# A change to a kernel

A Trainium2 kernel in Tile for eight cores. Each change is traced through the code before it is run; then its result is given, and at the end why.

## The inputs

From the reference program:

~~~python
D_MODEL = 1024
BATCH = 1
SEQ = 256
DEPTH = 2
CTX_LEN = 256
GRID_W = 64
HEAD_DIM = 64
N_MOD = 9
D_FF = 2816
EPS = 1e-6
NEG_INF = -1e30
NA_HEADS = 4
NA_WIN_H_MAX = 8
NA_WIN_W = 16
NA_QCB = 16
NA_KCB = 32
NA_WIDTH = NA_HEADS * HEAD_DIM
POOL_WINDOWS = (2, 4, 8, 16)
POOL_GROUPS = 4
POOL_WIDTH = 256
POOL_GC = POOL_WIDTH // POOL_GROUPS
GQA_Q_HEADS = 8
GQA_KV_HEADS = 2
GQA_GROUP = GQA_Q_HEADS // GQA_KV_HEADS
GQA_QB = 128
GQA_Q_WIDTH = GQA_Q_HEADS * HEAD_DIM
GQA_KV_WIDTH = GQA_KV_HEADS * HEAD_DIM
ROPE_THETA = 10000.0
OFF_A_Q = 0
OFF_A_K = OFF_A_Q + NA_WIDTH
OFF_A_V = OFF_A_K + NA_WIDTH
OFF_B_U = OFF_A_V + NA_WIDTH
OFF_C_Q = OFF_B_U + POOL_WIDTH
OFF_C_K = OFF_C_Q + GQA_Q_WIDTH
OFF_C_V = OFF_C_K + GQA_KV_WIDTH
D_IN = OFF_C_V + GQA_KV_WIDTH
D_MIX = NA_WIDTH + POOL_WIDTH + GQA_Q_WIDTH
kernel_name = 'hybrid_na_pool_gqa_macaron_dit'
_drawn_inputs = setup_float32
def setup_float32(seed: int = 0) -> dict:
    key = jax.random.key(0)
    ks = jax.random.split(key, 20)
    nrm = jax.random.normal
    f32 = jnp.float32
    return {
        'x': nrm(ks[0], (BATCH, SEQ, D_MODEL), f32),
        'c': nrm(ks[1], (BATCH, D_MODEL), f32),
        'ctx': nrm(ks[2], (BATCH, CTX_LEN, D_MODEL), f32),
        'c_ctx': nrm(ks[3], (D_MODEL,), f32),
        'w_ada': nrm(ks[4], (DEPTH, D_MODEL, N_MOD * D_MODEL), f32) * D_MODEL ** -0.5,
        'b_ada': nrm(ks[5], (DEPTH, N_MOD * D_MODEL), f32) * 0.02,
        'norm_g': 1.0 + 0.05 * nrm(ks[6], (DEPTH, 3, D_MODEL), f32),
        'ffn1_up': nrm(ks[7], (DEPTH, D_MODEL, 2 * D_FF), f32) * D_MODEL ** -0.5,
        'ffn1_down': nrm(ks[8], (DEPTH, D_FF, D_MODEL), f32) * D_FF ** -0.5,
        'ffn2_up': nrm(ks[9], (DEPTH, D_MODEL, 2 * D_FF), f32) * D_MODEL ** -0.5,
        'ffn2_down': nrm(ks[10], (DEPTH, D_FF, D_MODEL), f32) * D_FF ** -0.5,
        'w_in': nrm(ks[11], (DEPTH, D_MODEL, D_IN), f32) * D_MODEL ** -0.5,
        'w_out': nrm(ks[12], (DEPTH, D_MIX, D_MODEL), f32) * D_MIX ** -0.5,
        'na_rpb': nrm(ks[13], (DEPTH, NA_HEADS, 2 * NA_WIN_H_MAX - 1, 2 * NA_WIN_W - 1), f32) * 0.1,
        'pool_w': nrm(ks[14], (DEPTH, POOL_GROUPS, POOL_GC, POOL_GC), f32) * POOL_GC ** -0.5,
        'pool_scale': 1.0 + 0.1 * nrm(ks[15], (DEPTH, POOL_WIDTH), f32),
        'q_norm_g': 1.0 + 0.05 * nrm(ks[16], (DEPTH, HEAD_DIM), f32),
        'k_norm_g': 1.0 + 0.05 * nrm(ks[17], (DEPTH, HEAD_DIM), f32),
        'final_g': 1.0 + 0.05 * nrm(ks[18], (D_MODEL,), f32),
    }
def setup_float32(seed=0):
    import zlib
    import numpy as np
    out = dict(_drawn_inputs(seed))
    spreads = {}
    factors = {'na_rpb': 8.0, 'q_norm_g': 8.0, 'k_norm_g': 8.0}
    for name, (base, spread) in spreads.items():
        noise = np.random.default_rng([zlib.crc32(name.encode()), seed]).standard_normal(out[name].shape)
        drawn = base * np.exp(spread * noise) if base else spread * noise
        out[name] = __import__('jax').numpy.asarray(drawn.astype(out[name].dtype))
    for name, factor in factors.items():
        out[name] = (out[name] * factor).astype(out[name].dtype)
    return out
def setup_inputs():
    return {k: jnp.asarray(v).astype(jnp.bfloat16) for k, v in setup_float32(0).items()}
~~~

## The kernel

This version passes the check below.

~~~python
import numpy as np
import concourse.bass as bass
from concourse import mybir
BF = mybir.dt.bfloat16
F32 = mybir.dt.float32
FH = mybir.dt.float16
ALU = mybir.AluOpType
ACTF = mybir.ActivationFunctionType
AXX = mybir.AxisListType.X
AX8 = ("core_a", "core_b", "hbm")
AX4 = ("core_a", "core_b")
GROUPS = [list(range(8))]
EPS = 1e-6
def input_shard_spec():
    return {
        "x": (None, None, AX8),
        "ctx": (None, None, AX8),
        "c": (None, AX8),
        "c_ctx": (AX8,),
        "w_ada": (None, AX8, None),
        "norm_g": (None, None, AX8),
        "ffn1_down": (None, AX8, None),
        "ffn2_down": (None, AX8, None),
        "w_in": (None, AX8, None),
        "w_out": (None, None, AX8),
        "na_rpb": (None, AX4, None, None),
        "pool_w": (None, AX4, None, None),
        "pool_scale": (None, AX4),
        "final_g": (AX8,),
    }
def _bf16(a):
    import ml_dtypes
    return np.ascontiguousarray(a, dtype=np.float32).astype(ml_dtypes.bfloat16)
def _tables():
    n, gw, hd = 256, 64, 64
    t = {}
    inv = 10000.0 ** (-np.arange(0, hd // 2, 2, dtype=np.float32) / (hd // 2))
    pos = np.arange(n)
    ar = (pos // gw).astype(np.float32)[:, None] * inv[None]
    ac = (pos % gw).astype(np.float32)[:, None] * inv[None]
    cos = np.concatenate([np.cos(ar), np.cos(ar), np.cos(ac), np.cos(ac)], 1)
    sin = np.concatenate([-np.sin(ar), np.sin(ar), -np.sin(ac), np.sin(ac)], 1)
    t["rope"] = np.ascontiguousarray(
        np.stack([cos, sin]).reshape(2, 2, 128, 64).transpose(2, 0, 1, 3)).astype(np.float32)
    cq = np.arange(64)
    c0 = np.clip(cq - 8, 0, 48)
    kc = np.arange(64)
    valid = (kc[None] >= c0[:, None]) & (kc[None] < c0[:, None] + 16)
    m = np.where(valid, 0.0, -1e30)[::-1]
    m = np.tile(m[None, :, None, :], (2, 1, 4, 1)).reshape(128, 256)
    eye = np.eye(128)
    anti = np.zeros((128, 128))
    for b in range(2):
        for i in range(64):
            anti[b * 64 + 63 - i, b * 64 + i] = 1
    sel = np.zeros((128, 16))
    sel[np.arange(128), np.arange(128) // 8] = 1
    ones = np.ones((128, 128))
    t["cb"] = _bf16(np.concatenate([eye, anti, ones, sel, m], 1))
    pm = np.zeros((8, 128, 2, 128), np.float32)
    for r in range(8):
        w = (2, 4, 8, 16)[r // 2]
        tt = np.arange(n)
        lo = np.clip(tt - w // 2, 0, n)
        hi = np.clip(tt - w // 2 + w, 0, n)
        M = np.zeros((n, n), np.float32)
        for i in range(n):
            M[lo[i]:hi[i], i] = 1.0 / (hi[i] - lo[i])
            M[i, i] -= 1
        hh = 1 - r % 2
        pm[r] = M[:, hh * 128:hh * 128 + 128].reshape(2, 128, 128).transpose(1, 0, 2)
    t["pm"] = pm.astype(np.float16)
    return t
def kernel(tc, ins, outs):
    nc = tc.nc
    out = outs[0]
    T = _tables()
    from contextlib import ExitStack
    es = ExitStack()
    wp = es.enter_context(tc.sbuf_pool(name="wp", bufs=1))
    cp = es.enter_context(tc.sbuf_pool(name="cp", bufs=1))
    wk = es.enter_context(tc.sbuf_pool(name="wk", bufs=2))
    pp = es.enter_context(tc.psum_pool(name="pp", bufs=2))
    def ps(tag="ms", dt=F32):
        return pp.tile([128, 512] if dt == F32 else [128, 1024], dt, name=tag, tag=tag, bufs={"up": 4, "dn": 2, "ms": 2}[tag])
    V, S, G, PE, SY = nc.vector, nc.scalar, nc.gpsimd, nc.tensor, nc.sync
    rope_d = nc.inline_tensor(T["rope"], name="rope_tab")
    cb_d = nc.inline_tensor(T["cb"], name="cb_tab")
    pm_d = nc.inline_tensor(T["pm"], name="pm_tab")
    pid = SY.partition_id()
    pidv = V.partition_id()
    hv = V.snap(pidv % 2)
    myh = hv * 128
    oth = (1 - hv) * 128
    hg = {}
    st = {}
    ar = {}
    oa = {}
    for l in range(2):
        for i in range(3):
            for s in (0, 1):
                if l == 1 and i == 2 and s == 1:
                    continue
                if l == 1:
                    hg[l, i, s] = hg[0, i, s]
                    st[l, i, s] = st[0, i, s]
                    continue
                hg[l, i, s] = cp.tile([128, 8, 258], FH, name=f"hg{l}{i}{s}")
                st[l, i, s] = cp.tile([128, 256], BF, name=f"st{l}{i}{s}")
        for i in (0, 2):
            for s in (0, 1):
                if l == 1 and i == 2 and s == 1:
                    continue
                if l == 1:
                    ar[l, i, s] = ar[0, i, s]
                    continue
                ar[l, i, s] = cp.tile([128, 8, 256], FH, name=f"ar{l}{i}{s}")
        for s in (0, 1):
            if l == 1 and s == 1:
                continue
            if l == 1:
                oa[l, s] = oa[0, s]
                continue
            oa[l, s] = cp.tile([128, 8, 256], FH, name=f"oa{l}{s}")
    mr = [cp.tile([128, 8, n], F32, name=f"mr{j}") for j, n in enumerate((4, 6, 8, 18))]
    sh = [cp.tile([128, 8, 2], FH, name=f"sh{l}") for l in range(2)]
    wi = [cp.tile([128, 8, 448], BF, name=f"wi{l}") for l in range(2)]
    fo = ar[0, 0, 1]
    fs = cp.tile([128, 8, 2], F32, name="fs")
    alldst = list({id(t): t for t in [*hg.values(), *st.values(), *ar.values(), *oa.values(), *mr, *sh, *wi, fo, fs]}.values())
    nsem = len(hg) * 2 + len(ar) + len(oa) + len(mr) + len(sh) + len(wi) + 2
    cc = es.enter_context(tc.collective(
        replica_groups=GROUPS, shared_outs=[t[:] for t in alldst], sems=nsem))
    semi = iter(cc.sems)
    def bcast(dst, src, **kw):
        s_ = next(semi)
        inc = cc.remote_dma_broadcast_einops(dst, src, remote_sem=s_, **kw)
        cc.wait_inc(s_, inc, acquire=[dst])
    paced = []
    WINDOW = 3072
    def wl(out_, in_):
        n = 1
        for q in out_.shape[1:]:
            n *= q
        n *= 4 if out_.dtype == F32 else 2
        i_ = SY.dma_start(out=out_, in_=in_)
        a = n
        for prev, m in reversed(paced):
            a += m
            if a > 2 * WINDOW:
                tc.add_manual_dep(i_.ins, prev.ins.name, mybir.DependencyInfo(mybir.DependencyClass.Sync, mybir.DependencyReason.DATA), reason="pace")
                break
        paced.append((i_, n))
    crow = cp.tile([128, 2], BF, name="crow")
    SY.dma_start(out=crow[:, 0:1], in_=ins["c"][0].unsqueeze(1))
    SY.dma_start(out=crow[:, 1:2], in_=ins["c_ctx"][:].unsqueeze(1))
    wada = [wp.tile([128, 9216], BF, name=f"wada{l}", tag="wada", bufs=1) for l in range(2)]
    SY.dma_start(out=wada[0][:, 0:2048], in_=ins["w_ada"][0, :, 0:2048])
    cb = cp.tile([128, 656], BF, name="cb")
    SY.dma_start(out=cb[:, 0:400], in_=cb_d[:, 0:400])
    eye, anti, ones, sel, msk = cb[:, 0:128], cb[:, 128:256], cb[:, 256:384], cb[:, 384:400], cb[:, 400:656]
    ch = cp.tile([128, 256], FH, name="ch")
    eyeh, onesh = ch[:, 0:128], ch[:, 128:256]
    brow = cp.tile([128, 2, 128], BF, name="brow")
    V.memset(brow[:], 0.0)
    SY.dma_start(out=brow[0:72, :, :], in_=ins["b_ada"][:, :].rearrange("l (m d) -> m l d", d=128))
    grow = cp.tile([128, 128], BF, name="grow")
    V.memset(grow[:], 0.0)
    SY.dma_start(out=grow[0:6, :], in_=ins["norm_g"][:, :, :].rearrange("l i d -> (l i) d"))
    grow2 = cp.tile([128, 128], BF, name="grow2")
    V.memset(grow2[:], 0.0)
    xin = [wk.tile([128, 2, 128], BF, name=f"xin{s}", bufs=1) for s in range(2)]
    for s, nm in ((1, "ctx"), (0, "x")):
        SY.dma_start(out=xin[s][:], in_=ins[nm][0].rearrange("(a p) f -> p a f", p=128))
    V.tensor_copy(eyeh, eye)
    V.tensor_copy(onesh, ones)
    mhalf = cp.tile([128, 1], F32, name="mhalf")
    V.memset(mhalf[:], -0.5)
    up, dn, wo, wraw = {}, {}, {}, {}
    def load_up(l, i):
        t = wp.tile([128, 8, 704], BF, name=f"up{l}{i}", tag="up", bufs=2)
        src = ins["ffn1_up" if i == 0 else "ffn2_up"]
        for k in (0, 2, 4, 6):
            for b in (0, 1):
                wl(t[:, k:k + 2, b * 352:b * 352 + 352],
                   src[l, k * 128:k * 128 + 256, bass.ds(pid * 352 + b * 2816, 352)].rearrange("(k p) f -> p k f", p=128))
        up[l, i] = t
    def load_dn(l, i):
        t = wp.tile([128, 3, 1024], BF, name=f"dn{l}{i}", tag="dn", bufs=2)
        src = ins["ffn1_down" if i == 0 else "ffn2_down"]
        for j in range(2):
            wl(t[:, j, :], src[l, j * 128:j * 128 + 128, :])
        wl(t[0:96, 2, :], src[l, 256:352, :])
        dn[l, i] = t
    def load_win(l):
        wraw[l] = wk.tile([128, 1792], BF, name="wraw", bufs=1)
        wl(wraw[l][:, 0:1024], ins["w_in"][l, :, 0:1024])
        wl(wraw[l][:, 1024:1792], ins["w_in"][l, :, 1024:1792])
    def load_ada(l, a, b, n):
        w = (b - a) // n
        for q in range(n):
            wl(wada[l][:, a + q * w:a + q * w + w], ins["w_ada"][l, :, a + q * w:a + q * w + w])
    def stage_win(l):
        w = wraw[l]
        sg = wk.tile([128, 8, 448], BF, name="wsg", bufs=1)
        S.copy(sg[:, :, 0:64], w[:, 1024:1536].rearrange("p (r c) -> p r c", c=64))
        for j, off in ((1, 1536), (2, 1664)):
            for g in range(2):
                S.copy(sg[:, 4 * g:4 * g + 4, j * 64:j * 64 + 64],
                       w[:, off + g * 64:off + g * 64 + 64].unsqueeze(1).to_broadcast([128, 4, 64]))
        for j, off, sc in ((3, 512, None), (4, 768, None), (5, 0, 0.125), (6, 256, None)):
            src4 = w[:, off:off + 256].rearrange("p (g c) -> p g c", c=64)
            for h_ in range(2):
                dst = sg[:, :, j * 64:j * 64 + 64].rearrange("p (g h) c -> p g h c", h=2)[:, :, h_, :]
                if sc is None:
                    S.copy(dst, src4)
                else:
                    S.activation(out=dst, in_=src4, func=ACTF.Copy, scale=sc)
        bcast(wi[l][:], sg[:], rearrange="R p S f -> S p R f")
    def load_wo(l):
        t = wp.tile([128, 8, 2, 128], BF, name=f"wo{l}", tag="wo", bufs=2)
        src = ins["w_out"]
        wl(t[0:64, :, 0, :], src[l, 512:1024, :].rearrange("(r p) d -> p r d", p=64))
        t2 = t[64:128].rearrange("p (g h) x d -> p g h x d", h=2)
        oas = src[l, 0:256, :].rearrange("(g p) d -> p g d", p=64)
        obs = src[l, 256:512, :].rearrange("(g p) d -> p g d", p=64)
        for h_ in range(2):
            wl(t2[:, :, h_, h_, :], oas)
            wl(t2[:, :, h_, 1 - h_, :], obs)
        wo[l] = t
    def dup_wo(l):
        S.copy(wo[l][0:64, :, 1, :], wo[l][0:64, :, 0, :])
    th = wk.tile([128, 2], F32, name="cth")
    S.activation(out=th[:], in_=crow[:], func=ACTF.Tanh, scale=0.5)
    sc2 = cp.tile([128, 2], F32, name="sc2")
    V.scalar_tensor_tensor(out=sc2[:], in0=th[:], scalar=1.0, in1=crow[:], op0=ALU.add, op1=ALU.mult)
    scb = cp.tile([128, 2], FH, name="scb")
    V.tensor_scalar(out=scb[:], in0=sc2[:], scalar1=0.5, scalar2=None, op0=ALU.mult)
    mod = [cp.tile([128, 9, 2], F32, name=f"mod{l}") for l in range(2)]
    gs = [cp.tile([128, 3, 2], F32, name=f"gs{l}") for l in range(2)]
    ggs = {}
    gT = cp.tile([128, 16], F32, name="gT")
    bT = [cp.tile([128, 72], F32, name=f"bT{l}") for l in range(2)]
    h = [cp.tile([128, 256], F32, name=f"h{s}") for s in range(2)]
    ssend = {}
    for l in range(2):
        for i in range(3):
            for s in range(2):
                if (l, i, s) in hg:
                    ssend[l, i, s] = cp.tile([128, 258], FH, name=f"ss{l}{i}{s}")
                    V.memset(ssend[l, i, s][:, 257:258], 0.0)
    def prep_vecs():
        for l in range(2):
            p_ = ps(dt=BF)
            PE.transpose(p_[:, 0:128], brow[:, l, :], eye)
            V.tensor_copy(bT[l][:], p_[:, 0:72])
        p_ = ps(dt=BF)
        PE.transpose(p_[:, 0:128], grow[:], eye)
        V.tensor_copy(gT[:, 0:6], p_[:, 0:6])
    def prep_vecs2():
        p_ = ps(dt=BF)
        PE.transpose(p_[:, 0:128], grow2[:], eye)
        V.tensor_copy(gT[:, 6:10], p_[:, 6:10])
    def prep_x(s):
        p_ = ps(dt=BF)
        for a in range(2):
            PE.transpose(p_[:, a * 128:a * 128 + 128], xin[s][:, a, :], eye)
        S.copy(h[s][:], p_[:, 0:256])
    def mods(l, m0, m1, dst):
        n = m1 - m0
        p_ = ps("up")
        for m in range(m0, m1):
            for j in range(8):
                ct = m * 8 + j
                o_ = (ct - m0 * 8) * 2
                PE.matmul(p_[:, o_:o_ + 2], lhsT=wada[l][:, ct * 128:ct * 128 + 128], rhs=scb[:], start=True, stop=True)
        snd = wk.tile([128, 8, n * 2], F32, name=f"msnd_{n}", bufs=1)
        for m in range(n):
            V.scalar_tensor_tensor(
                out=snd[:, :, 2 * m:2 * m + 2], in0=bT[l][:, (m0 + m) * 8:(m0 + m) * 8 + 8].unsqueeze(2).to_broadcast([128, 8, 2]),
                scalar=0.125, in1=p_[:, m * 16:m * 16 + 16].rearrange("p (j s) -> p j s", s=2), op0=ALU.mult, op1=ALU.add)
        bcast(dst[:], snd[:], rearrange="R p S f -> S p R f")
        V.tensor_reduce(out=mod[l][:, m0:m1, :].rearrange("p m s -> p (m s)"), in_=dst[:].rearrange("p r f -> p f r"), axis=AXX, op=ALU.add)
    def mod_vecs(l, i):
        for s in range(2):
            V.scalar_tensor_tensor(out=gs[l][:, i, s:s + 1], in0=mod[l][:, 3 * i + 1, s:s + 1], scalar=1.0,
                                   in1=gT[:, l * 3 + i:l * 3 + i + 1], op0=ALU.add, op1=ALU.mult)
            if (l, i, s) in ssend:
                V.tensor_copy(ssend[l, i, s][:, 256:257], mod[l][:, 3 * i, s:s + 1])
    def gate(l, m):
        if m != 5:
            V.tensor_scalar(out=mod[l][:, m, :], in0=mod[l][:, m, :], scalar1=0.25, scalar2=None, op0=ALU.mult)
    nxt = lambda l, i: (l, i + 1) if i < 2 else (l + 1, 0)
    def pre_h(l, i, s):
        l2, i2 = nxt(l, i)
        gg = cp.tile([128, 1], F32, name=f"gg{l}{i}{s}")
        g2 = gs[l2][:, i2, s:s + 1] if l2 < 2 else gT[:, 6:7]
        V.tensor_scalar(out=gg[:], in0=mod[l][:, 3 * i + 2, s:s + 1], scalar1=g2, scalar2=None, op0=ALU.mult)
        hG = wk.tile([128, 256], F32, name=f"hG{s}", bufs=1)
        V.tensor_scalar(out=hG[:], in0=h[s][:], scalar1=g2, scalar2=None, op0=ALU.mult)
        ggs[l, i, s] = (gg, hG)
    def stats(l, i, s):
        sq = wk.tile([128, 256], BF, name="sq")
        S.activation(out=sq[:], in_=h[s][:], func=ACTF.Square)
        p_ = ps()
        PE.matmul(p_[0:16, 0:256], lhsT=sel, rhs=sq[:], start=True, stop=True)
        ss_ = wk.tile([16, 256], BF, name="stsend", bufs=3)
        S.copy(ss_[:], p_[0:16, 0:256])
        bcast(st[l, i, s][:], ss_[:], repeat="R p f -> S (R p) f")
    def upd_h(l, i, s, p_):
        l2, i2 = nxt(l, i)
        gg, hG = ggs[l, i, s]
        if l2 < 2:
            sd = ssend[l2, i2, s]
            V.scalar_tensor_tensor(out=sd[:, 0:256], in0=p_[:, 0:256], scalar=gg[:], in1=hG[:], op0=ALU.mult, op1=ALU.add)
            bcast(hg[l2, i2, s][:], sd[:], repeat="R p f -> S p R f")
        V.scalar_tensor_tensor(out=h[s][:], in0=p_[:, 0:256], scalar=mod[l][:, 3 * i + 2, s:s + 1], in1=h[s][:], op0=ALU.mult, op1=ALU.add)
        if l2 < 2:
            stats(l2, i2, s)
    def first_h(s):
        sd = ssend[0, 0, s]
        V.tensor_scalar(out=sd[:, 0:256], in0=h[s][:], scalar1=gs[0][:, 0, s:s + 1], scalar2=None, op0=ALU.mult)
        bcast(hg[0, 0, s][:], sd[:], repeat="R p f -> S p R f")
    rcs, Rs = {}, {}
    def rstd_col(l, i, s):
        pc = ps()
        for t in range(2):
            PE.matmul(pc[:, t:t + 1], lhsT=st[l, i, s][:, t * 128:t * 128 + 128], rhs=ones[:, 0:1], start=True, stop=True)
        ms = wk.tile([128, 2], F32, name="ms", bufs=2)
        V.tensor_scalar(out=ms[:], in0=pc[:, 0:2], scalar1=1.0 / 1024, scalar2=EPS, op0=ALU.mult, op1=ALU.add)
        rc = wk.tile([128, 2], F32, name="rc", bufs=2)
        G.tensor_tensor(out=rc[:], in0=ms[:], in1=mhalf[:].to_broadcast([128, 2]), op=ALU.pow)
        dg = wk.tile([128, 2, 128], FH, name="dg", bufs=2)
        for t in range(2):
            V.tensor_scalar(out=dg[:, t, :], in0=eyeh, scalar1=rc[:, t:t + 1], scalar2=None, op0=ALU.mult)
        rcs[l, i, s] = (rc, dg)
    def rstd_row(l, i, s):
        rc, dg = rcs[l, i, s]
        p_ = ps()
        PE.matmul(p_[:, 0:256], lhsT=onesh, rhs=dg[:].rearrange("p t c -> p (t c)"), start=True, stop=True)
        R = wk.tile([128, 256], F32, name="Rt", bufs=2)
        S.copy(R[:], p_[:, 0:256])
        Rs[l, i, s] = R
    hids, upst, dnst = {}, {}, {}
    def U(l, i, s, t, part):
        w = 128 if t < 2 else 96
        x_ = hg[l, i, s]
        W = up[l, i]
        if t == 0 and part == 0:
            hids[l, i, s] = wk.tile([128, 3, 256], FH, name="hid", bufs=2)
        p_ = ps("up")
        off = 352 * part + t * 128
        for k in range(8):
            PE.matmul(p_[0:w, 0:257], lhsT=W[:, k, off:off + w], rhs=x_[:, k, 0:257], start=(k == 0), stop=(k == 7))
        upst[l, i, s, t, part] = p_
    def E(l, i, s, t):
        w = 128 if t < 2 else 96
        pa, pb = upst[l, i, s, t, 0], upst[l, i, s, t, 1]
        R = Rs[l, i, s]
        hid = hids[l, i, s]
        za = wk.tile([128, 256], FH, name="za")
        zb = wk.tile([128, 256], FH, name="zb")
        zc = wk.tile([128, 256], FH, name="zc")
        th = wk.tile([128, 256], FH, name="th")
        ww = wk.tile([128, 256], FH, name="ww")
        ba = wk.tile([128, 1], F32, name="ba", bufs=3)
        V.tensor_copy(ba[0:w], pa[0:w, 256:257])
        V.tensor_tensor(out=za[0:w], in0=pa[0:w, 0:256], in1=R[0:w], op=ALU.mult)
        S.activation(out=zc[0:w], in_=za[0:w], func=ACTF.Identity, bias=ba[0:w])
        S.activation(out=th[0:w], in_=zc[0:w], func=ACTF.Tanh, scale=0.5)
        V.tensor_tensor(out=zb[0:w], in0=pb[0:w, 0:256], in1=R[0:w], op=ALU.mult)
        V.scalar_tensor_tensor(out=ww[0:w], in0=zb[0:w], scalar=pb[0:w, 256:257], in1=zc[0:w], op0=ALU.add, op1=ALU.mult)
        V.scalar_tensor_tensor(out=hid[0:w, t, :], in0=th[0:w], scalar=1.0, in1=ww[0:w], op0=ALU.add, op1=ALU.mult)
    def U0(l, i, s):
        U(l, i, s, 0, 0)
        rstd_col(l, i, s)
        U(l, i, s, 0, 1)
    def U1(l, i, s):
        U(l, i, s, 1, 0)
        rstd_row(l, i, s)
        E(l, i, s, 0)
        U(l, i, s, 1, 1)
        E(l, i, s, 1)
    def U2(l, i, s):
        U(l, i, s, 2, 0)
        U(l, i, s, 2, 1)
        E(l, i, s, 2)
    def dmm(l, i, s, p_, j, t):
        w = 128 if t < 2 else 96
        o_ = (j % 2) * 256
        PE.matmul(p_[:, o_:o_ + 256], lhsT=dn[l, i][0:w, t, j * 128:j * 128 + 128], rhs=hids[l, i, s][0:w, t, :],
                  start=(t == 0 and j % 2 == 0), stop=(t == 2), skip_group_check=True)
    def D1(l, i, s):
        pl = [ps("dn"), ps("dn")]
        dnst[l, i, s] = pl
        for t in range(2):
            for j in range(4):
                dmm(l, i, s, pl[j // 2], j, t)
    def D2(l, i, s):
        pl = dnst[l, i, s]
        sd = wk.tile([128, 8, 256], FH, name="arsend", tag="arsend", bufs=2)
        def ev(b, p_):
            (S.copy if b % 2 == 0 else V.tensor_copy)(sd[:, 2 * b:2 * b + 2, :].rearrange("p j f -> p (j f)"), p_[:])
        for j in range(4):
            dmm(l, i, s, pl[j // 2], j, 2)
            if j % 2:
                ev(j // 2, pl[j // 2])
        for b in (2, 3):
            p_ = ps("dn")
            for t in range(3):
                for j in (2 * b, 2 * b + 1):
                    dmm(l, i, s, p_, j, t)
            ev(b, p_)
        bcast(ar[l, i, s][:], sd[:], rearrange="R p S f -> S p R f")
    def SUM(l, i, s):
        p_ = ps()
        for r in range(8):
            PE.matmul(p_[:, 0:256], lhsT=eyeh, rhs=ar[l, i, s][:, r, :], start=(r == 0), stop=(r == 7))
        upd_h(l, i, s, p_)
    gq = cp.tile([128, 2, 2, 64], BF, name="gq")
    tabc = [cp.tile([128, 2, 2, 64], F32, name=f"tabc{l}") for l in range(2)]
    tabs = [cp.tile([128, 2, 2, 64], F32, name=f"tabs{l}") for l in range(2)]
    gcx = [cp.tile([128, 2, 64], F32, name=f"gcx{l}") for l in range(2)]
    biasm = [cp.tile([128, 256], BF, name=f"biasm{l}") for l in range(2)]
    poolw = cp.tile([64, 2, 64], BF, name="poolw")
    pmt = cp.tile([128, 2, 128], FH, name="pmt")
    rope = wk.tile([128, 2, 2, 64], F32, name="rope", bufs=1)
    def mixer_loads():
        wl(cb[:, 400:656], cb_d[:, 400:656])
        wl(grow2[6:7, :], ins["final_g"][:].unsqueeze(0))
        wl(grow2[8:10, 0:64], ins["pool_scale"][:, :])
        wl(rope[:], rope_d[:, :, :, :])
        for j, nm in ((0, "q_norm_g"), (1, "k_norm_g")):
            wl(gq[:, :, j, :], ins[nm][:, :].unsqueeze(0).to_broadcast([128, 2, 64]))
        wl(poolw[:], ins["pool_w"][:, 0, :, :].rearrange("l c d -> c l d"))
        wl(pmt[:], pm_d[bass.ds(pid, 1), :, :, :].rearrange("a p s t -> p (a s) t"))
        for l in range(2):
            base = ins["na_rpb"][l, 0, :, :]
            for q in range(2):
                off = l * 465 + (7 - q) * 31 + 15 - 63 - (pid % 2) * 62
                wl(biasm[l][q * 64:q * 64 + 64, :].rearrange("p (r c) -> p r c", c=64),
                   bass.AP(base.tensor, off, [[1, 64], [31, 4], [1, 64]]))
    def mixer_consts():
        for l in range(2):
            V.tensor_tensor(out=biasm[l][:], in0=biasm[l][:], in1=msk, op=ALU.add)
            for j in range(2):
                V.tensor_scalar(out=gcx[l][:, j, :], in0=gq[:, l, j, :], scalar1=0.125 if j == 0 else 1.0, scalar2=None, op0=ALU.mult)
            for t in range(2):
                V.tensor_tensor(out=tabc[l][:, t], in0=rope[:, 0, t, :].unsqueeze(1).to_broadcast([128, 2, 64]), in1=gcx[l][:], op=ALU.mult)
                for j in range(2):
                    for x_ in range(2):
                        f = lambda ap, y: ap.rearrange("p (x y c) -> p x y c", y=2, c=16)[:, :, y, :]
                        V.tensor_tensor(out=f(tabs[l][:, t, j, :], x_), in0=f(rope[:, 1, t, :], x_), in1=f(gcx[l][:, j, :], 1 - x_), op=ALU.mult)
    biasB = {}
    def win_bias(l, s):
        p_ = ps()
        for k in range(8):
            PE.matmul(p_[:, 0:320], lhsT=sh[l][:, k, s:s + 1].to_broadcast([128, 128]), rhs=wi[l][:, k, 0:320], start=(k == 0), stop=(k == 7))
        t = wk.tile([128, 320], F32, name=f"biasB{s}", bufs=1)
        S.copy(t[:], p_[:, 0:320])
        biasB[l, s] = t
    kcT, kaT, qcT, qaT, vv, xts, qkn, oss = {}, {}, {}, {}, {}, {}, {}, {}
    need_q = lambda l, s: not (l == 1 and s == 1)
    def P0(l, s):
        if s == 1:
            kcT[l] = wk.tile([64, 512], FH, name="kcT", bufs=1)
            kaT[l] = wk.tile([64, 512], FH, name="kaT", bufs=1)
        xts[l, s] = wk.tile([128, 2, 2, 64], F32, name="xt", bufs=2)
        vv[l, s] = wk.tile([128, 2, 192], FH, name=f"vu{s}")
        pl = []
        for t in range(2):
            p_ = ps("up")
            for k in range(8):
                PE.matmul(p_[:, 0:320], lhsT=hg[l, 1, s][:, k, t * 128:t * 128 + 128], rhs=wi[l][:, k, 0:320], start=(k == 0), stop=(k == 7))
            pl.append(p_)
            if t == 0:
                rstd_col(l, 1, s)
        rc = rcs[l, 1, s][0]
        for t in range(2):
            V.scalar_tensor_tensor(out=xts[l, s][:, t].rearrange("p a c -> p (a c)"), in0=pl[t][:, 0:128], scalar=rc[:, t:t + 1], in1=biasB[l, s][:, 0:128], op0=ALU.mult, op1=ALU.add)
        x4 = xts[l, s][:].rearrange("p t j c -> p (t j) c")
        sq = wk.tile([128, 4, 64], F32, name="sqk", tag="ropeB", bufs=1)
        V.tensor_tensor(out=sq[:], in0=x4, in1=x4, op=ALU.mult)
        rq = wk.tile([128, 4], F32, name="rq")
        V.tensor_reduce(out=rq[:], in_=sq[:], axis=AXX, op=ALU.add)
        V.tensor_scalar(out=rq[:], in0=rq[:], scalar1=1.0 / 64, scalar2=EPS, op0=ALU.mult, op1=ALU.add)
        G.tensor_tensor(out=rq[:], in0=rq[:], in1=mhalf[:].to_broadcast([128, 4]), op=ALU.pow)
        A = wk.tile([128, 4, 64], F32, name="ropeA", bufs=1)
        if s == 0:
            V.tensor_tensor(out=A[:], in0=x4, in1=tabc[l][:].rearrange("p t j c -> p (t j) c"), op=ALU.mult)
            B = wk.tile([128, 4, 64], F32, name="ropeB", bufs=1)
            f = lambda ap, yy: ap.rearrange("p a (x y c) -> p (a x) y c", y=2, c=16)[:, :, yy, :]
            for y in range(2):
                V.tensor_tensor(out=f(B[:], y), in0=f(x4, 1 - y), in1=f(tabs[l][:].rearrange("p t j c -> p (t j) c"), y), op=ALU.mult)
            V.tensor_tensor(out=A[:], in0=A[:], in1=B[:], op=ALU.add)
        else:
            for t in range(2):
                V.tensor_tensor(out=A[:, 2 * t:2 * t + 2, :], in0=xts[l, s][:, t], in1=gcx[l][:], op=ALU.mult)
        qk = wk.tile([128, 4, 64], FH, name="qkn", bufs=2)
        V.tensor_tensor(out=qk[:], in0=A[:], in1=rq[:].unsqueeze(2).to_broadcast([128, 4, 64]), op=ALU.mult)
        qkn[l, s] = qk
        for t in range(2):
            V.scalar_tensor_tensor(out=vv[l, s][:, t, :], in0=pl[t][:, 128:320], scalar=rc[:, t:t + 1], in1=biasB[l, s][:, 128:320], op0=ALU.mult, op1=ALU.add)
    def PK(l, s):
        p_ = ps("up")
        for k in range(8):
            PE.matmul(p_[:, 0:257], lhsT=wi[l][:, k, 320:448], rhs=hg[l, 1, s][:, k, 0:257], start=(k == 0), stop=(k == 7))
        rstd_row(l, 1, s)
        z = wk.tile([128, 256], F32, name="zqk", bufs=1)
        V.tensor_tensor(out=z[:], in0=p_[:, 0:256], in1=Rs[l, 1, s][:], op=ALU.mult)
        bq = wk.tile([128, 1], F32, name="bq")
        V.tensor_copy(bq[:], p_[:, 256:257])
        S.activation(out=kaT[l][:, s * 256:s * 256 + 256], in_=z[64:128, :], func=ACTF.Identity, bias=bq[64:128])
        if need_q(l, s):
            qaT[l, s] = wk.tile([64, 128], FH, name=f"qaT{s}")
            V.tensor_scalar(out=qaT[l, s][:], in0=z[0:64, bass.ds(myh, 128)], scalar1=bq[0:64], scalar2=None, op0=ALU.add)
    def TR(l, s):
        qk = qkn[l, s]
        p_ = ps("ms", FH)
        for j in (1, 0):
            for t in range(2):
                if j == 0 and not need_q(l, s):
                    continue
                PE.transpose(p_[0:64, (j * 2 + t) * 128:(j * 2 + t) * 128 + 128], qk[:, 2 * t + j, :], eyeh)
        S.copy(kcT[l][:, s * 256:s * 256 + 256], p_[0:64, 256:512])
        if need_q(l, s):
            qcT[l, s] = wk.tile([64, 256], FH, name=f"qcT{s}")
            V.tensor_copy(qcT[l, s][:], p_[0:64, 0:256])
    Pst = {}
    def SC(l, s, u):
        k0 = 0 if s == 0 else 256
        nk = 512 - k0
        if (l, s) not in oss:
            oss[l, s] = wk.tile([128, 256], FH, name="osend", bufs=2)
        sp = ps("up")
        if u < 2:
            PE.matmul(sp[:, 0:nk], lhsT=qcT[l, s][:, u * 128:u * 128 + 128], rhs=kcT[l][:, k0:512], start=True, stop=True)
        else:
            PE.matmul(sp[:, 0:nk], lhsT=qaT[l, s][:], rhs=kaT[l][:, k0:512], start=True, stop=(s == 1))
            if s == 0:
                PE.matmul(sp[:, 0:256], lhsT=anti, rhs=biasm[l][:], start=False, stop=True)
        nm = wk.tile([128, 1], F32, name="nm", bufs=3)
        V.tensor_reduce(out=nm[:], in_=sp[:, 0:nk], axis=AXX, op=ALU.max, negate=True)
        P = wk.tile([128, 512], FH, name="P", bufs=2)
        sm = wk.tile([128, 1], F32, name="sm", bufs=3)
        S.activation(out=P[:, 0:nk], in_=sp[:, 0:nk], func=ACTF.Exp, bias=nm[:], accum_out=sm[:])
        V.reciprocal(out=sm[:], in_=sm[:])
        V.tensor_scalar(out=P[:, 0:nk], in0=P[:, 0:nk], scalar1=sm[:], scalar2=None, op0=ALU.mult)
        Pst[l, s, u] = P
    def TP(l, s, u):
        nt = 4 if s == 0 else 2
        P = Pst[l, s, u]
        tp = ps("dn", FH)
        for t in range(nt):
            PE.transpose(tp[:, t * 128:t * 128 + 128], P[:, t * 128:t * 128 + 128], eyeh)
        PT = wk.tile([128, 4, 128], FH, name="PT", bufs=2)
        S.copy(PT[:, 0:nt, :].rearrange("p a b -> p (a b)"), tp[:, 0:nt * 128])
        Pst[l, s, u] = PT
    def PV(l, s, u):
        nt = 4 if s == 0 else 2
        PT = Pst[l, s, u]
        os_ = oss[l, s]
        op = ps()
        for t in range(nt):
            kt = t + (0 if s == 0 else 2)
            vu = vv[l, 0 if kt < 2 else 1]
            vo = 0 if u < 2 else 64
            PE.matmul(op[0:64, 0:128], lhsT=vu[:, kt % 2, vo:vo + 64], rhs=PT[:, t, :], start=(t == 0), stop=(t == nt - 1))
        if u < 2:
            V.tensor_copy(os_[0:64, u * 128:u * 128 + 128], op[0:64, 0:128])
        else:
            V.tensor_copy(os_[64:128, bass.ds(myh, 128)], op[0:64, 0:128])
    def POOL(l, s):
        yp = ps()
        for t in range(2):
            PE.matmul(yp[0:64, 0:128], lhsT=vv[l, s][:, t, 128:192], rhs=pmt[:, t, :], start=(t == 0), stop=(t == 1))
        y = wk.tile([64, 128], FH, name="ypool")
        S.copy(y[:], yp[0:64, 0:128])
        Pst[l, s, 3] = y
    def POOL2(l, s):
        if (l, s) not in oss:
            oss[l, s] = wk.tile([128, 256], FH, name="osend", bufs=2)
        zp = ps()
        PE.matmul(zp[0:64, 0:128], lhsT=poolw[:, l, :], rhs=Pst[l, s, 3][:], start=True, stop=True)
        V.tensor_scalar(out=oss[l, s][64:128, bass.ds(oth, 128)], in0=zp[0:64, 0:128], scalar1=gT[0:64, 8 + l:9 + l], scalar2=None, op0=ALU.mult)
    def OSEND(l, s):
        bcast(oa[l, s][:], oss[l, s][:], repeat="R p f -> S p R f")
    def WO(l, s):
        p_ = ps()
        for hh in range(2):
            for r in range(8):
                PE.matmul(p_[:, hh * 128:hh * 128 + 128], lhsT=wo[l][:, r, hh, :], rhs=oa[l, s][:, r, hh * 128:hh * 128 + 128], start=(r == 0), stop=(r == 7))
        upd_h(l, 1, s, p_)
    def shift_bcast(l):
        t = wk.tile([128, 2], FH, name="shs")
        V.tensor_copy(t[:], mod[l][:, 3, :])
        bcast(sh[l][:], t[:], repeat="R p f -> S p R f")
    C, X = 1, 0
    es.enter_context(tc.manual_schedule(engines={mybir.EngineType.PE, mybir.EngineType.SP}))
    load_up(0, 0)
    load_dn(0, 0)
    prep_vecs()
    mods(0, 0, 2, mr[0])
    prep_x(C)
    prep_x(X)
    mod_vecs(0, 0)
    first_h(C)
    first_h(X)
    stats(0, 0, C)
    stats(0, 0, X)
    load_ada(0, 2048, 5120, 3)
    load_win(0)
    load_ada(0, 5120, 9216, 4)
    mixer_loads()
    load_wo(0)
    load_up(0, 2)
    load_dn(0, 2)
    load_ada(1, 0, 9216, 9)
    U0(0, 0, C); U1(0, 0, C); U2(0, 0, C)
    D1(0, 0, C)
    U0(0, 0, X)
    D2(0, 0, C)
    stage_win(0)
    mods(0, 2, 5, mr[1])
    gate(0, 2)
    mod_vecs(0, 1)
    shift_bcast(0)
    U1(0, 0, X)
    pre_h(0, 0, C)
    pre_h(0, 0, X)
    U2(0, 0, X)
    SUM(0, 0, C)
    D1(0, 0, X); D2(0, 0, X)
    win_bias(0, C)
    win_bias(0, X)
    prep_vecs2()
    mixer_consts()
    mods(0, 5, 9, mr[2])
    gate(0, 8)
    mod_vecs(0, 2)
    P0(0, C); PK(0, C)
    load_up(1, 0); load_dn(1, 0); load_win(1); load_wo(1)
    pre_h(0, 1, C)
    SUM(0, 0, X)
    pre_h(0, 1, X)
    SC(0, C, 2); POOL(0, C); POOL2(0, C)
    TR(0, C)
    SC(0, C, 0); SC(0, C, 1)
    TP(0, C, 2); PV(0, C, 2)
    TP(0, C, 0); PV(0, C, 0)
    P0(0, X); PK(0, X)
    TP(0, C, 1); PV(0, C, 1)
    OSEND(0, C)
    SC(0, X, 2); POOL(0, X); POOL2(0, X)
    TR(0, X)
    SC(0, X, 0); SC(0, X, 1)
    dup_wo(0)
    WO(0, C)
    TP(0, X, 2); PV(0, X, 2)
    TP(0, X, 0); PV(0, X, 0)
    TP(0, X, 1); PV(0, X, 1)
    OSEND(0, X)
    mods(1, 0, 9, mr[3])
    gate(1, 2); gate(1, 8)
    for i in range(3):
        mod_vecs(1, i)
    shift_bcast(1)
    U0(0, 2, C); U1(0, 2, C)
    pre_h(0, 2, C)
    WO(0, X)
    pre_h(0, 2, X)
    U2(0, 2, C); D1(0, 2, C)
    stage_win(1)
    U0(0, 2, X)
    D2(0, 2, C)
    load_up(1, 2); load_dn(1, 2)
    U1(0, 2, X); U2(0, 2, X)
    SUM(0, 2, C)
    pre_h(1, 0, C)
    D1(0, 2, X); D2(0, 2, X)
    U0(1, 0, C); U1(1, 0, C)
    SUM(0, 2, X)
    pre_h(1, 0, X)
    U2(1, 0, C); D1(1, 0, C)
    U0(1, 0, X)
    D2(1, 0, C)
    U1(1, 0, X); U2(1, 0, X)
    SUM(1, 0, C)
    D1(1, 0, X); D2(1, 0, X)
    win_bias(1, C); win_bias(1, X)
    P0(1, C); PK(1, C)
    SUM(1, 0, X)
    pre_h(1, 1, X)
    TR(1, C)
    P0(1, X); PK(1, X)
    SC(1, X, 2); POOL(1, X); POOL2(1, X)
    TR(1, X)
    SC(1, X, 0); SC(1, X, 1)
    TP(1, X, 2); PV(1, X, 2)
    TP(1, X, 0); PV(1, X, 0)
    TP(1, X, 1); PV(1, X, 1)
    OSEND(1, X)
    dup_wo(1)
    WO(1, X)
    pre_h(1, 2, X)
    U0(1, 2, X); U1(1, 2, X); U2(1, 2, X)
    D1(1, 2, X); D2(1, 2, X)
    p_ = ps()
    for r in range(8):
        PE.matmul(p_[:, 0:256], lhsT=eyeh, rhs=ar[1, 2, X][:, r, :], start=(r == 0), stop=(r == 7))
    gg, hG = ggs[1, 2, X]
    hf = wk.tile([128, 256], FH, name="hf", bufs=1)
    V.scalar_tensor_tensor(out=hf[:], in0=p_[:, 0:256], scalar=gg[:], in1=hG[:], op0=ALU.mult, op1=ALU.add)
    V.scalar_tensor_tensor(out=h[X][:], in0=p_[:, 0:256], scalar=mod[1][:, 8, X:X + 1], in1=h[X][:], op0=ALU.mult, op1=ALU.add)
    sq = wk.tile([128, 256], BF, name="sq")
    S.activation(out=sq[:], in_=h[X][:], func=ACTF.Square)
    p_ = ps("dn", FH)
    for a in range(2):
        PE.transpose(p_[:, a * 128:a * 128 + 128], hf[:, a * 128:a * 128 + 128], eyeh)
    fsd = wk.tile([128, 256], FH, name="fsd", bufs=1)
    V.tensor_copy(fsd[:], p_[:, 0:256])
    bcast(fo[:], fsd[:], repeat="R p f -> S p R f")
    p_ = ps()
    for a in range(2):
        PE.matmul(p_[:, a:a + 1], lhsT=sq[:, a * 128:a * 128 + 128], rhs=ones[:, 0:1], start=True, stop=True)
    fss = wk.tile([128, 2], F32, name="fss", bufs=1)
    V.tensor_copy(fss[:], p_[:, 0:2])
    bcast(fs[:], fss[:], repeat="R p f -> S p R f")
    rf = wk.tile([128, 2], F32, name="rf", bufs=1)
    V.tensor_reduce(out=rf[:], in_=fs[:].rearrange("p r a -> p a r"), axis=AXX, op=ALU.add)
    V.tensor_scalar(out=rf[:], in0=rf[:], scalar1=1.0 / 1024, scalar2=EPS, op0=ALU.mult, op1=ALU.add)
    G.tensor_tensor(out=rf[:], in0=rf[:], in1=mhalf[:].to_broadcast([128, 2]), op=ALU.pow)
    for a in range(2):
        o = wk.tile([128, 8, 128], BF, name="oout", tag="arsend", bufs=2)
        V.tensor_scalar(out=o[:], in0=fo[:, :, a * 128:a * 128 + 128], scalar1=rf[:, a:a + 1], scalar2=None, op0=ALU.mult)
        (SY if a == 0 else S).dma_start(out=out[0, a * 128:a * 128 + 128, :].rearrange("p (r d) -> p r d", d=128), in_=o[:])
    es.close()
~~~

## The check

Each version is built for the chip and then run in the instruction-level simulator with its race detector on. The run must end, and the outputs must be finite and agree with the reference within bounds. A version can fail by a data race, a semaphore race, a deadlock, NaN or inf, wrong values, a read of memory that it has not written, or a refusal by the build. The simulator fills memory that was never written with NaN and refuses most reads of bytes that still belong to an earlier tile. Tile gives a tile its slot at its first write; tiles of one tag take their slots in the order in which the code first writes them, while other ready work may be reordered; a deadlock over slots is found when the kernel is built.

## Change 1, to the kernel above

~~~diff
--- before.py
+++ after.py
@@ -92,6 +92,8 @@
     hv = V.snap(pidv % 2)
     myh = hv * 128
     oth = (1 - hv) * 128
+    es.enter_context(tc.manual_schedule(engines={
+        mybir.EngineType.PE, mybir.EngineType.SP, mybir.EngineType.DVE, mybir.EngineType.Activation, mybir.EngineType.Pool}))
     hg = {}
     st = {}
     ar = {}
@@ -280,6 +282,7 @@
                 out=snd[:, :, 2 * m:2 * m + 2], in0=bT[l][:, (m0 + m) * 8:(m0 + m) * 8 + 8].unsqueeze(2).to_broadcast([128, 8, 2]),
                 scalar=0.125, in1=p_[:, m * 16:m * 16 + 16].rearrange("p (j s) -> p j s", s=2), op0=ALU.mult, op1=ALU.add)
         bcast(dst[:], snd[:], rearrange="R p S f -> S p R f")
+    def mods_in(l, m0, m1, dst):
         V.tensor_reduce(out=mod[l][:, m0:m1, :].rearrange("p m s -> p (m s)"), in_=dst[:].rearrange("p r f -> p f r"), axis=AXX, op=ALU.add)
     def mod_vecs(l, i):
         for s in range(2):
@@ -596,18 +599,8 @@
         V.tensor_copy(t[:], mod[l][:, 3, :])
         bcast(sh[l][:], t[:], repeat="R p f -> S p R f")
     C, X = 1, 0
-    es.enter_context(tc.manual_schedule(engines={mybir.EngineType.PE, mybir.EngineType.SP}))
     load_up(0, 0)
     load_dn(0, 0)
-    prep_vecs()
-    mods(0, 0, 2, mr[0])
-    prep_x(C)
-    prep_x(X)
-    mod_vecs(0, 0)
-    first_h(C)
-    first_h(X)
-    stats(0, 0, C)
-    stats(0, 0, X)
     load_ada(0, 2048, 5120, 3)
     load_win(0)
     load_ada(0, 5120, 9216, 4)
@@ -616,43 +609,55 @@
     load_up(0, 2)
     load_dn(0, 2)
     load_ada(1, 0, 9216, 9)
+    prep_vecs()
+    mods(0, 0, 2, mr[0])
+    prep_x(C)
+    prep_x(X)
+    stats(0, 0, C)
+    stats(0, 0, X)
+    mods_in(0, 0, 2, mr[0])
+    mod_vecs(0, 0)
+    first_h(C)
+    first_h(X)
     U0(0, 0, C); U1(0, 0, C); U2(0, 0, C)
     D1(0, 0, C)
     U0(0, 0, X)
     D2(0, 0, C)
+    mods(0, 2, 5, mr[1])
+    U1(0, 0, X)
     stage_win(0)
-    mods(0, 2, 5, mr[1])
+    U2(0, 0, X)
+    mods_in(0, 2, 5, mr[1])
     gate(0, 2)
     mod_vecs(0, 1)
-    shift_bcast(0)
-    U1(0, 0, X)
     pre_h(0, 0, C)
     pre_h(0, 0, X)
-    U2(0, 0, X)
+    shift_bcast(0)
     SUM(0, 0, C)
     D1(0, 0, X); D2(0, 0, X)
+    mods(0, 5, 9, mr[2])
+    prep_vecs2()
+    mixer_consts()
     win_bias(0, C)
     win_bias(0, X)
-    prep_vecs2()
-    mixer_consts()
-    mods(0, 5, 9, mr[2])
+    P0(0, C); PK(0, C)
+    load_up(1, 0); load_dn(1, 0); load_win(1); load_wo(1)
+    SUM(0, 0, X)
+    mods_in(0, 5, 9, mr[2])
     gate(0, 8)
     mod_vecs(0, 2)
-    P0(0, C); PK(0, C)
-    load_up(1, 0); load_dn(1, 0); load_win(1); load_wo(1)
     pre_h(0, 1, C)
-    SUM(0, 0, X)
     pre_h(0, 1, X)
+    TR(0, C)
     SC(0, C, 2); POOL(0, C); POOL2(0, C)
-    TR(0, C)
     SC(0, C, 0); SC(0, C, 1)
     TP(0, C, 2); PV(0, C, 2)
     TP(0, C, 0); PV(0, C, 0)
-    P0(0, X); PK(0, X)
     TP(0, C, 1); PV(0, C, 1)
     OSEND(0, C)
+    P0(0, X); PK(0, X)
+    TR(0, X)
     SC(0, X, 2); POOL(0, X); POOL2(0, X)
-    TR(0, X)
     SC(0, X, 0); SC(0, X, 1)
     dup_wo(0)
     WO(0, C)
@@ -661,23 +666,24 @@
     TP(0, X, 1); PV(0, X, 1)
     OSEND(0, X)
     mods(1, 0, 9, mr[3])
+    U0(0, 2, C); U1(0, 2, C)
+    WO(0, X)
+    U2(0, 2, C); D1(0, 2, C)
+    mods_in(1, 0, 9, mr[3])
     gate(1, 2); gate(1, 8)
     for i in range(3):
         mod_vecs(1, i)
     shift_bcast(1)
-    U0(0, 2, C); U1(0, 2, C)
     pre_h(0, 2, C)
-    WO(0, X)
     pre_h(0, 2, X)
-    U2(0, 2, C); D1(0, 2, C)
-    stage_win(1)
     U0(0, 2, X)
     D2(0, 2, C)
     load_up(1, 2); load_dn(1, 2)
     U1(0, 2, X); U2(0, 2, X)
     SUM(0, 2, C)
+    D1(0, 2, X); D2(0, 2, X)
+    stage_win(1)
     pre_h(1, 0, C)
-    D1(0, 2, X); D2(0, 2, X)
     U0(1, 0, C); U1(1, 0, C)
     SUM(0, 2, X)
     pre_h(1, 0, X)
@@ -688,19 +694,19 @@
     SUM(1, 0, C)
     D1(1, 0, X); D2(1, 0, X)
     win_bias(1, C); win_bias(1, X)
+    dup_wo(1)
     P0(1, C); PK(1, C)
     SUM(1, 0, X)
     pre_h(1, 1, X)
     TR(1, C)
     P0(1, X); PK(1, X)
+    TR(1, X)
     SC(1, X, 2); POOL(1, X); POOL2(1, X)
-    TR(1, X)
     SC(1, X, 0); SC(1, X, 1)
     TP(1, X, 2); PV(1, X, 2)
     TP(1, X, 0); PV(1, X, 0)
     TP(1, X, 1); PV(1, X, 1)
     OSEND(1, X)
-    dup_wo(1)
     WO(1, X)
     pre_h(1, 2, X)
     U0(1, 2, X); U1(1, 2, X); U2(1, 2, X)
~~~

### Trace

1. The hunks in order:
 - `tc.manual_schedule` moves up and now names PE, SP, DVE, Activation and Pool. Before, it named PE and SP only.
 - `mods` is split, with its final `tensor_reduce` from `dst` (`mr`) becoming `mods_in`.
 - The first loads (`wada`, `wraw`, `up`, `dn`, `wo` tags) are written before `prep_vecs`.
 - The layer 0 calls are reordered: `stats`/`first_h`, `stage_win(0)`, `mods(0,5,9)`, `SUM(0,0,X)`, `TR` before `SC`, `P0(0,X)` after `OSEND(0,C)`. `dup_wo(0)` and `WO(0,C)` keep their places.
 - The final reduce of `mods(1,…)`, now `mods_in`, and `stage_win(1)` move.
 - In layer 1, `dup_wo(1)` goes before `P0(1,C)` and `TR(1,X)` before `SC`.

2. Is any operand new? None is; the `mods_in` reduce is the old line with the same `mr` tile. Its three layer 0 calls and one layer 1 call each follow the matching `mods`, and `mod_vecs`, `gate` and `pre_h` come after them. `SUM(0,0,C)` finds `ggs[0,0,C]` from `pre_h(0,0,C)` written above it. `pre_h(0,1,X)` comes after `SUM(0,0,X)`, so it scales the updated `h`. These reads have their writers.

3. Does `load_ada(1, 0, 9216, 9)`, written ahead of `prep_vecs`, block SP? `wada` has `bufs=1`, so `wada[1]` waits for the last read of `wada[0]`, in `mods(0,5,9)` on PE. The loads needed up to there are all earlier on SP: `up00`, `dn00`, `wada[0]`, `wraw`, mixer constants. The order of the `wl` calls is unchanged, so pacing is the same. SP waits and PE proceeds, which closes it. It also shows that a first write may wait on a reader later in the text, if that reader is on another queue and does not depend on the waiter.

4. PSUM tag `up`, 4 slots: `U0(0,0,X)` leaves two tiles live, `mods(0,2,5)` takes a third and drains it within itself, and `U1(0,0,X)` takes another and then `E` frees two. At most three or four are live. Tag `dn`: `D1` holds two and `D2` drains them before the next two. Tag `rc`/`dg`, 2 slots: C then X, each read before a third. These close.

5. Tag `P`: `P = wk.tile([128, 512], FH, name="P", bufs=2)`. Each head runs `SC` for u=2, 0, 1 before the first `TP`, so three tiles are wanted with two slots. For C: `SC(0,C,2)` takes slot 0 and `SC(0,C,0)` slot 1. The Exp of `SC(0,C,1)` on ACT waits until `TP(0,C,2)` has transposed the first tile on PE. Can PE get there? Its queue is the `SC` matmuls, `POOL`, `POOL2`, then `TP(0,C,2)`. `POOL2` needs `y` from an `S.copy` that precedes that Exp. `TP` needs P normalised by DVE, which is earlier too, and a free `dn` slot. PE reaches `TP`, the slot frees, and ACT goes on.

6. For X, the text reads `SC(0, X, 0); SC(0, X, 1)`, `dup_wo(0)`, `WO(0, C)`, `TP(0, X, 2)`. By now `TP(0,C,1)` is done, so X2 and X0 take the two slots. The Exp of `SC(0,X,1)`, `S.activation(out=P[:, 0:nk]...)`, needs a slot from X2 or X0, and their last readers are `TP(0,X,2)` and `TP(0,X,0)` on PE. On PE, both stand behind `WO(0,C)`.

7. Does `WO(0,C)` depend on ACT? With hh=1 it reads `lhsT=wo[l][:, r, hh, :]` over all 128 partitions. Rows 0:64 of that half are written only by `dup_wo`: `S.copy(wo[l][0:64, :, 1, :], wo[l][0:64, :, 0, :])`, as `load_wo` fills `t[0:64, :, 0, :]` alone. That copy is on Activation, after the Exp of `SC(0,X,1)` in the text. Activation is now in the manual set, so the copy may not pass the Exp.

8. The ring: Exp X1 (ACT) waits for a P slot; the slot waits for `TP(0,X,2)` (PE); that is behind `WO(0,C)` (PE); that waits for `dup_wo(0)` (ACT); that is behind Exp X1. Before the change Activation was free, and `dup_wo(0)`, needing only the `wo` load, could run early. The Trainium skill's overview page says each engine has its own instruction stream, and nothing there lets a later ACT instruction overtake.

9. Layer 1: `dup_wo(1)` is ahead of `P0(1,C)`, and `WO(1,X)` follows every `TP(1,X,…)`. No ring there.

10. Forecast: the ring of step 8 involves fixed orders on two queues and a two-slot tag, so it holds on every schedule and should be found when slots are assigned, before any value is computed. No other fault was found.

Verdict before the run: it deadlocks (chance of passing: 6 in 100).

### Result

The version deadlocked.

~~~text
concourse.bass_interp.DeadlockException: Deadlock detected!
Tile up12_1501 (needed by I-1502, InstDMACopy from kernel.py::148) is waiting for a slot of tag 'up' of pool 'wp' (bufs=2); all of that tag's slots are held by up02_257, up10_875.
Tile P_1113 (needed by I-1115, InstActivation from kernel.py::549) is waiting for a slot of tag 'P' (without tag= or offset=, a tile's tag is its name) of pool 'wk' (bufs=2); all of that tag's slots are held by P_1087, P_1104.
If the tiles on a line above must be live at the same time, raise bufs= for their tag or give some of them another tag.
Core 0, ins I-1116, InstReciprocal from kernel.py::550 deadlocked waiting for instruction I-1115, InstActivation from kernel.py::549 to complete in instruction I-1116
Core 0, ins I-1117, InstTensorScalarPtr from kernel.py::551 deadlocked waiting for instruction I-1116, InstReciprocal from kernel.py::550 to complete in instruction I-1117
Core 0, ins I-1117, InstTensorScalarPtr from kernel.py::551 deadlocked waiting for instruction I-1115, InstActivation from kernel.py::549 to complete in instruction I-1117
Core 0, ins I-1118, InstTensorCopy from kernel.py::234 deadlocked waiting for instruction I-1115, InstActivation from kernel.py::549 to start in instruction I-1118
Core 0, ins I-1128, InstMatmult from kernel.py::595 deadlocked waiting for instruction I-1118, InstTensorCopy from kernel.py::234 to complete in instruction I-1128
Core 0, ins I-1129, InstMatmult from kernel.py::595 deadlocked waiting for instruction I-1118, InstTensorCopy from kernel.py::234 to complete in instruction I-1129
Core 0, ins I-1129, InstMatmult from kernel.py::595 deadlocked waiting for instruction I-1128, InstMatmult from kernel.py::595 to start in instruction I-1129
Core 0, ins I-1130, InstMatmult from kernel.py::595 deadlocked waiting for instruction I-1129, InstMatmult from kernel.py::595 to start in instruction I-1130
Core 0, ins I-1131, InstMatmult from kernel.py::595 deadlocked wait
~~~

## Trying a fix

Step 8 found this ring: `P_1113` waits on `P_1087` and `P_1104`, I-1118 is the copy of `dup_wo(0)`, I-1128 a matmul of `WO(0, C)`. PE must reach `TP(0, X, 2)` first; moving only the copy leaves `stats` inside `WO(0, C)` waiting on ACT.

~~~diff
--- before.py
+++ after.py
@@ -661,6 +661,6 @@
     SC(0, X, 0); SC(0, X, 1)
     dup_wo(0)
+    TP(0, X, 2); PV(0, X, 2)
     WO(0, C)
-    TP(0, X, 2); PV(0, X, 2)
     TP(0, X, 0); PV(0, X, 0)
     TP(0, X, 1); PV(0, X, 1)
~~~

`TP(0, X, 2)` needs only its P tile and a free `dn` slot, so it frees the P slot; the Exp, `dup_wo(0)` and the `PT` copy then follow. `WO(0, C)` still precedes `pre_h(0, 2, C)` and `U0(0, 2, C)`. The `up12` wait ends with `U2(0, 2, X)`, which needs nothing later from SP. `ms` tiles drain in text order. The remaining risk is a later slot ring or a remote race that the build stop hid. Chance of passing: 84 in 100.

The patched version passed the check.

The run confirms that with `TP(0, X, 2); PV(0, X, 2)` ahead of `WO(0, C)` the check passes; the patched version was not run on a chip. It cures the fault and keeps all five engines in the manual order. It gives up `WO(0, C)` running ahead of `TP(0, X, 2); PV(0, X, 2)` on PE. No run tested moving `dup_wo(0)` alone, so the claim about `stats` rests on the code.

## Why change 1 failed

The rule comes from the code: a slot is freed by its last reader, and a pinned queue cannot step round a waiting instruction. So that reader must not stand behind work that needs a later instruction of the waiting queue.

The kernel before the change had the same calls and `bufs=2`, but Activation and DVE were outside `manual_schedule`, so the copy and the work of `stats` could pass the Exp.

On a chip. The build stops while the instructions are being ordered, so no program exists and nothing reaches a chip.

The trace in hindsight. No second fault showed in the run. Steps 6 to 8 decided it and hold. Step 5's conclusion holds too: for C no copy needed by PE stands between the third Exp and `TP(0,C,2)`. Its words "Each head" are wrong: the three `SC` calls, `u` = 2, 0 and 1, are those of one stream, C or X. The trace stopped at `dup_wo(0)`. In the code `WO(0,C)` also ends in `stats`, whose matmul on PE needs a Square on the same pinned Activation queue, so a second path leads back to the Exp. The patched version moves `WO(0,C)` past the transpose, which opens both. Step 3 treated the `SP` loads as harmless, and the passing run fits that, as their order is unchanged. Step 9's layer 1 order raises no ring in the code, and the patched version keeps it.

To carry over. When an engine is added to `manual_schedule`, list what each of its instructions may wait for, and for every tag with fewer slots than tiles written before the first release, check that neither the releasing reader nor anything ahead of it on its own pinned queue depends on a later instruction of that engine.
